# A change to a kernel

A Trainium2 kernel in raw Bass. Each change is traced through the code before it is run; then its result is given, and at the end why.

## The inputs

From the reference program:

~~~python
D_MODEL = 1024
BATCH = 1
SEQ = 512
DEPTH = 1
D_INNER = 2 * D_MODEL
SSD_HEAD_DIM = 64
SSD_HEADS = D_INNER // SSD_HEAD_DIM
SSD_GROUPS = 4
SSD_HEADS_PER_GROUP = SSD_HEADS // SSD_GROUPS
SSD_STATE = 128
CONV_WIDTH = 4
CHUNK = 128
XBC_WIDTH = D_INNER + 2 * SSD_GROUPS * SSD_STATE
DT_MIN = 0.001
DT_MAX = 0.1
POOL_WINDOWS = (2, 4, 8, 16)
POOL_GROUPS = len(POOL_WINDOWS)
POOL_WIDTH = D_MODEL
POOL_GROUP_WIDTH = POOL_WIDTH // POOL_GROUPS
N_BRANCHES = 2
D_FF = 4 * D_MODEL
N_MOD = 6
NORM_EPS = 1e-5
IN_SPLITS = (D_INNER,
             D_INNER + XBC_WIDTH,
             D_INNER + XBC_WIDTH + SSD_HEADS,
             D_INNER + XBC_WIDTH + SSD_HEADS + POOL_WIDTH)
IN_COLS = IN_SPLITS[-1] + N_BRANCHES * D_MODEL
DEPTH_2 = 2
CHUNK_2 = 64
N_META = 16
Q_BLOCK = 128
N_A = max(1, DEPTH_2 // 2)
N_B = DEPTH_2 - N_A
N_HEADS = 8
A_HEAD_DIM = D_MODEL // N_HEADS
A_KV_HEADS = 2
IDX_HEADS = 8
IDX_DIM = 64
TOPK_MAX = 256
A_Q = N_HEADS * A_HEAD_DIM
D_FF_2 = 2816
def setup_inputs(seed=0):
    out = dict(first_inputs(seed))
    for name, value in second_inputs(seed + 1).items():
        if name != "x":
            out[name + "_2"] = value
    return out
def setup_inputs(seed=0):
    import zlib
    import numpy as np
    out = dict(_drawn_inputs(seed))
    spreads = {}
    factors = {'conv_b': 6.65,
     'qn_a_2': 8.0,
     'kn_a_2': 8.0,
     'kn_b_2': 7.225,
     'qn_b_2': 8.0,
     'lam_q1_2': 64.0,
     'lam_k1_2': 64.0,
     'lam_q2_2': 8.0,
     'lam_k2_2': 5.276,
     'conv_b_2': 5.967,
     'subln_b_2': 2.734}
    for name, (base, spread) in spreads.items():
        noise = np.random.default_rng([zlib.crc32(name.encode()), seed]).standard_normal(out[name].shape)
        drawn = base * np.exp(spread * noise) if base else spread * noise
        out[name] = __import__('jax').numpy.asarray(drawn.astype(out[name].dtype))
    for name, factor in factors.items():
        out[name] = (out[name] * factor).astype(out[name].dtype)
    return out
~~~

## The kernel

This version passes the check below. Parts that the changes do not touch are left out, as marked.

~~~python
import math
from contextlib import ExitStack
import numpy as np
import concourse.bass as bass
from concourse import mybir
ALU = mybir.AluOpType
ACT = mybir.ActivationFunctionType
AX_X = mybir.AxisListType.X
F32 = mybir.dt.float32
F32R = mybir.dt.float32r
BF16 = mybir.dt.bfloat16
P = 128
D = 1024
KD = D // P
S = 512
META = 16
T = META + S
# ... lines 18 to 20 left out
REMOVED = -3e38
# ... lines 22 to 35 left out
QH = 8
FF2 = 2816
NF = FF2 // P
# ... lines 39 to 49 left out
PG = -(-NROWS // P)
BASE = 16512
TILE = T * 4
TILE1 = S * 4
A_R = 0
A_HH = A_R + KD * TILE
A_HL = A_HH + KD * TILE
A_RING = A_HL + KD * TILE
A_CONST = A_RING + 6 * 4096
A_MISC = A_CONST + 6464
A_F = A_MISC + 7 * TILE
# ... lines 61 to 82 left out
        self.eng, self.sem, self.n, self.turn = eng, sem, 0, 0
# ... lines 84 to 89 left out
class Linear:
    def __init__(self, plan, groups, src, hi, lo, kts=(8,), cols=P, block1=True, kbase=None):
        self.U0, self.G0 = plan["U"], plan["G"]
        self.groups, self.src, self.hi, self.lo, self.kts, self.cols = groups, src, hi, lo, kts, cols
        self.upg = len(kts)
        self.block1 = block1
        self.kbase = kbase
        self.last = False
        plan["U"] += groups * self.upg
        plan["G"] += groups
def pair_loop(eng, link, lo, hi, body, per=0):
# ... lines 101 to 118 left out
def two_block_program(nc, I, out):
    ctx = ExitStack()
    with ctx:
        sems = {}
        def sem(name):
            if name not in sems:
                sems[name] = ctx.enter_context(nc.semaphore(name))
            return sems[name]
        def at(name, shape, dt, addr):
            return nc.alloc_sbuf_tensor_at(name, shape, dt, offset=BASE + addr)
        PS = ctx.enter_context(nc.psum_tensor("PS", [P, 8, 512], F32))
        def bank(b):
            return PS[:, b, :]
        R = at("resid", [P, KD, T], F32, A_R)
        HH = at("op_hi", [P, KD, T], F32R, A_HH)
        HL = at("op_lo", [P, KD, T], F32R, A_HL)
# ... lines 135 to 145 left out
        small = at("small", [P, 64], F32, A_CONST + 3072 + PG * 512 + 512)
        assert 3072 + PG * 512 + 768 <= 6464
        rs = at("rstd", [P, T], F32, A_MISC)
        sacc = at("sumsq", [P, T], F32, A_MISC + TILE)
        sqt = at("square", [P, T], F32, A_MISC + 2 * TILE)
        et = [at(f"evac{i}", [P, T], F32, A_MISC + (3 + i) * TILE) for i in range(2)]
        vt = [at(f"norm_v{i}", [P, T], F32, A_MISC + (5 + i) * TILE) for i in range(2)]
        def pcol(name, i=0):
            return PC[:, bass.ds(ROWS[name] + i, 1)]
        F = A_F
# ... lines 156 to 197 left out
        A_Q = F + 16896
        pa = at("projA", [P, 17, T], F32, A_Q)
        vtokA = at("v_tokA", [P, 5, 256], F32, A_Q + 17 * TILE)
        wtok = at("wi_tok", [P, 5, 8], F32, A_Q + 17 * TILE + 5120)
        A_T = A_Q + 17 * TILE + 5120 + 160
# ... lines 203 to 206 left out
        rl = [at(f"relu{i}", [P, T], F32, A_T + (5 + i) * TILE) for i in range(2)]
        pr = [at(f"probs{i}", [P, T], F32, A_T + (7 + i) * TILE) for i in range(3)]
        lt = [at(f"rstd_head{i}", [P, T], F32, A_T + (10 + i) * TILE) for i in range(2)]
        kid = at("ki_twice", [P, T], F32, A_T + 12 * TILE)
        pt = [at(f"probsT{i}", [P, 5, P], F32, A_T + 13 * TILE + i * 2560) for i in range(2)]
# ... lines 212 to 217 stand in the diff
        QHl = at("q_op_lo", [P, KD, T], F32R, F + 55808)
        o_tok = at("o_tok", [P, 5, QH, P], F32, F + 72704)
        prB = [[[at(f"probsB{b}{m}{hp}", [P, w], F32, a + (2 * m + hp) * w * 4) for hp in range(2)] for m in range(2)]
               for b, (w, a) in enumerate(((400, F + 93184), (T, F + 99584)))]
        lamr = at("lam_rows", [P, 4, 64], F32, F + 93184)
# ... lines 223 to 241 left out
        plan = {"U": 0, "G": 0}
        def wsrc(w, col0, rows=P):
            v = w.rearrange("(k p) n -> p k n", p=P)
            def src(g, t, par, j, kt, cols):
                return v[:, 8 * j:8 * j + kt, bass.ds(g * P + col0, cols)]
            return src
# ... lines 248 to 271 left out
        L = {}
# ... lines 273 to 278 left out
        L["pw"] = Linear(plan, KD, pool_src, HH, HL, kts=(2,), kbase=lambda g: g // 2 * 2)
        L["bp"] = Linear(plan, KD, wsrc(w_bp, 0), PHh, PHl)
        L["out"] = Linear(plan, KD, wsrc(w_out, 0), HH, HL)
        for half in range(2):
            L[f"up{half}"] = Linear(plan, 16, wsrc(I["w_up"][0], half * 2048), HH, HL)
# ... lines 284 to 294 stand in the diff
        def slot_of(l, t, par, j, ahead=0):
            c = l.U0 + par * l.upg + j + ahead
            return c % 2, t * l.upg + c // 2
        def unit_of(l, t, par, j):
            return t * (2 * l.upg) + (l.U0 + par * l.upg + j)
# ... lines 300 to 302 left out
        def acc_view(l, par, rows=P):
            a = acc_of(l, par)
            return a[0:rows, 0, :] if l.block1 else a[0:rows, :, 0:TH]
        def halves(ap):
            return ap.rearrange("p (a n) -> p a n", a=2)
        def load(sp, l):
            def body(g, t, par):
                for j, kt in enumerate(l.kts):
                    slot, fills = slot_of(l, t, par, j)
                    sp.wait_ge(sem("w_split"), unit_of(l, t, par, j) + 1)
# ... lines 313 to 319 left out
        def split_hi(act, l, t, par, j):
            slot, fills = slot_of(l, t, par, j, 2)
            act.wait_ge(sem(f"w_landed{slot}"), fills * 16 + 16)
            act.wait_ge(sem("units_done"), unit_of(l, t, par, j) + 1)
            act.activation(whi[slot][:], wraw[slot][:], ACT.Copy).then_inc(sem("w_hi_ready"), 1)
        def split_lo(dve, l, t, par, j):
            slot, _ = slot_of(l, t, par, j, 2)
            dve.wait_ge(sem("w_hi_ready"), unit_of(l, t, par, j) + 3)
            dve.tensor_tensor(wlo[slot][:], wraw[slot][:], whi[slot][:].bitcast(F32), ALU.subtract).then_inc(
                sem("w_split"), 1)
        def evac_loop(act, l, evac, after=None, link=None, per=0, first=0, between=None,
                      start=0, stop=None):
            def body(g, t, par, split=True, between=None):
                for j in range(l.upg):
                    if j == l.upg - 1:
                        act.wait_ge(sem("units_done"), unit_of(l, t, par, j) + 1)
                        evac(g, t, par)
                    if split or (par * l.upg + j) < 2 * l.upg - 2:
                        split_hi(act, l, t, par, j)
                    if between and j == l.upg - 1:
                        between(g)
                    if j == l.upg - 1 and after:
                        after(g, t, par)
            n = l.groups - (2 if l.last else 0) if stop is None else stop
            for g in range(first):
                body(g, g // 2, g % 2, between=between)
            pair_loop(act, link, max(first, start), n, body, per)
            if l.last and stop is None:
                for par in range(2):
                    body(n + par, n // 2, par, False)
        def post_loop(dve, l, post=None, link=None, per=0, after=None, first=0, between=None,
                      start=0, stop=None):
            def body(g, t, par, split=True):
                for j in range(l.upg):
                    if j == l.upg - 1 and post:
                        post(g, t, par)
                    if split or (par * l.upg + j) < 2 * l.upg - 2:
                        split_lo(dve, l, t, par, j)
                    if j == l.upg - 1 and after:
                        after(g, t, par)
# ... lines 360 to 366 stand in the diff
                    body(n + par, n // 2, par, False)
        def evacuated(eng, l, t, par):
            eng.wait_ge(sem("evacuated"), t * 2 + (l.G0 + par + 3))
        def products_of(pe, l, t, par, ready=None):
            pe.wait_ge(sem("evacuated"), t * 2 + (l.G0 + par + 1))
# ... lines 372 to 375 left out
            for j, kt in enumerate(l.kts):
                slot, _ = slot_of(l, t, par, j)
                pe.wait_ge(sem("w_split"), unit_of(l, t, par, j) + 3)
# ... lines 379 to 387 left out
                last.then_inc(sem("units_done"), 1)
        def products(pe, l, ready, first=2, between=None):
            if ready:
                if isinstance(ready, str):
                    ready = ("norm_ready", KD * NORM[ready[:2]][1]) if ready[:2] in NORM else (ready, 0)
            first = l.groups if l.kbase else min(first, l.groups)
            for g in range(first):
                products_of(pe, l, g // 2, g % 2, ready if g < 2 or l.kbase else None)
                if between:
                    between(g)
            if l.groups > first:
                pair_loop(pe, None, first, l.groups, lambda g, t, par: products_of(pe, l, t, par))
# ... lines 400 to 404 left out
            pe.wait_ge(sem("sumsq_ready"), count)
# ... lines 406 to 418 left out
        def norm_hi(act, name, c0, hi):
            r0 = KD * NORM[name][1]
            for k in range(KD):
                act.wait_ge(sem("norm_v"), r0 + k + 1)
                act.activation(hi[:, k, c0:T], vt[k % 2][:, c0:T], ACT.Copy).then_inc(sem("norm_hi"), 1)
        def norm_rows(dve, link, name, c0, a, b, hi, lo, own):
# ... lines 425 to 428 left out
            def value(k):
# ... lines 430 to 432 left out
                else:
                    link(dve.scalar_tensor_tensor(vt[k % 2][:, c0:T], R[:, k, c0:T], a(k), rs[:, c0:T], ALU.mult,
                                                  ALU.mult))
                    dve.tensor_scalar(vt[k % 2][:, c0:T], vt[k % 2][:, c0:T], b(k), None, ALU.add).then_inc(
# ... lines 437 to 440 left out
            for k in range(KD):
# ... lines 442 to 446 left out
                dve.wait_ge(sem("norm_hi"), r0 + k + 1)
                dve.tensor_tensor(lo[:, k, c0:T], vt[k % 2][:, c0:T], hi[:, k, c0:T].bitcast(F32),
                                  ALU.subtract).then_inc(sem("norm_ready"), 1)
        def apart(pool):
            pool.wait_ge(sem("eps_set"), 2)
        RSTD = {"n3": 1, "n4": 2, "n5": 3, "n7": 4}
        SCALED, _done = {}, 0
        for _l in ("pa", "kw", "f0u", "f1u"):
            SCALED[_l] = _done
# ... lines 456 to 462 stand in the diff
            dve.scalar_tensor_tensor(lo[:, k, :], R[:, k, :], gain(k), hi[:, k, :].bitcast(F32), ALU.mult,
                                     ALU.subtract).then_inc(sem("norm_ready"), 1)
        def late_root(act, name):
            def between(g):
                if g == 1:
                    norm_root(act, name, 0, EPS2)
            return between
        def late_rstd(dve, name):
            def between(g):
                if g == 1:
                    dve.wait_ge(sem("norm_std"), NORM[name][0] + 1)
                    dve.reciprocal(rs[:, :], rs[:, :]).then_inc(sem("rstd"), 1)
            return between
        def late_sum(pe, name, count):
            def between(g):
                if g == 1:
                    norm_sum(pe, name, 0, count)
            return between
# ... lines 481 to 488 left out
        def attn_gain(k):
            return pcol("ln_attn_g_2", k)
        def times_c(dve, link, n, k0=0, k1=KD):
            u, slot, fill = (ADA_FIRST[n], n, 1) if n < 4 else (n, n % 2, n // 2)
            w, acc = wada[slot], ada_acc[u]
            if k0 == 0:
                dve.wait_ge(sem(f"ada_in{slot}"), 16 * fill)
                link(dve.tensor_scalar(acc[:], w[:, 0, :], small[:, 8:9], None, ALU.mult))
            for k in range(max(k0, 1), k1):
                ins = dve.scalar_tensor_tensor(acc[:], w[:, k, :], small[:, 8 + k:9 + k], acc[:], ALU.mult, ALU.add)
                if k < KD - 1:
# ... lines 500 to 506 stand in the diff
                act.wait_ge(sem("added"), t * 2 + (ADDED[name] + par + 1))
                dst = et[par][:, c0:T] if l.block1 else halves(et[par][:, :])
                scale = 1.0 if gate is None else modc[:, bass.ds(g + gate, 1)]
                act.activation(dst, acc_view(l, par), ACT.Copy, scale=scale).then_inc(sem("evacuated"), 1)
# ... lines 511 to 516 stand in the diff
                if stats:
                    pool.wait_ge(sem("norm_sum"), stats // KD)
                pool.wait_ge(sem("gn_sum"), 4)
                link(pool.memset(sacc[:, c0:T], 0.0))
            def body(g, t, par):
                evacuated(pool, l, t, par)
                apart(pool)
                r = R[:, bass.ds(g, 1), c0:T].rearrange("p o n -> p (o n)")
                e = et[par][:, c0:T]
                if stats is None:
                    pool.tensor_tensor(r, r, e, ALU.add).then_inc(sem("added"), 1)
                else:
                    link(pool.tensor_tensor(e, r, e, ALU.add))
                    squared = link.mark(pool.tensor_tensor(sqt[:, c0:T], e, e, ALU.mult))
                    pool.tensor_copy(r, e).then_inc(sem("added"), 1)
                    pool.wait_ge(link.sem, squared)
                    pool.tensor_tensor(sacc[:, c0:T], sacc[:, c0:T], sqt[:, c0:T], ALU.add).then_inc(
                        sem("sumsq_ready"), 1)
                    pool.wait_ge(sem("sumsq_ready"), t * 2 + (stats + par + 1))
            pair_loop(pool, link, 0, l.groups, body, 4 if stats is not None else 0)
# ... lines 537 to 539 left out
        TT = [(0, META, META, 1)] + [(META + P * j, P, META + P * (j + 1), j + 2) for j in range(NT)]
# ... lines 541 to 552 left out
        def logits(pe, b, i, q, k):
            q0, nq, nk, _ = TT[i]
# ... lines 555 to 605 left out
        O_PARTS = ((0, 0, 272), (1, 272, 256))
        def o_bank(h):
            return 0 if h < 6 else 4 + 2 * (h - 6)
# ... lines 609 to 672 left out
        def _(pool):
# ... lines 674 to 702 left out
                        pool.wait_ge(sem("evacuated"), L["z"].G0 + 4 * g + 6)
# ... lines 704 to 716 left out
                pool.wait_ge(sem("evacuated"), L["u"].G0 + k + 3)
# ... lines 718 to 731 left out
            pool.sem_inc(sem("added"), 2)
# ... lines 733 to 736 left out
                pool.tensor_tensor(z, z, et[par][:, 0:S], ALU.mult).then_inc(sem("added"), 1)
            pair_loop(pool, None, 0, KD, gate_ssd)
            def gate_pool(g, t, par):
# ... lines 740 to 744 left out
                pool.tensor_tensor(z, z, et[par][:, 0:S], ALU.add).then_inc(sem("added"), 1)
            pair_loop(pool, link, 0, KD, gate_pool, 2)
            resid_add(pool, link, "out", L["out"], 0)
            pool.dma_start(oh[:], I["const_onehot"]).then_inc(sem("table_in"), 16)
            pool.dma_start(tab[:], I["rel_table_2"]).then_inc(sem("table_in"), 16)
# ... lines 750 to 755 left out
            for k in range(KD):
                pool.wait_ge(sem("x_normed"), k + 1)
                link(pool.tensor_tensor(sqt[:, :], R[:, k, :], R[:, k, :], ALU.mult))
                pool.tensor_tensor(sacc[:, :], sacc[:, :], sqt[:, :], ALU.add).then_inc(sem("sumsq_ready"), 1)
                pool.wait_ge(sem("sumsq_ready"), 16 + k + 1)
# ... lines 761 to 768 left out
            scale_loop(pool, "pa", "n3", lambda g, par: tile_of(pa, g))
            scale_loop(pool, "kw", "n3", lambda g, par: pa[0:72, 16, :])
            pool.wait_ge(sem("scaled"), SCALED["kw"] + 1)
            pool.dma_start(kid[64:128, :], pa[0:64, 16, :]).then_inc(sem("kid_in"), 16)
            bias_mask(1)
            pool.sem_inc(sem("ms_used"), 2)
            for n, (i, h) in enumerate(combosA):
                if i == 0:
                    continue
                m = n - QH
                q0, nq, nk, _ = TT[i]
# ... lines 780 to 786 stand in the diff
            link(pool.memset(sel_head[64:128, 32:33], 1.0))
# ... lines 788 to 800 stand in the diff
        def _(act):
            for t in range(NT):
                act.dma_start(xin[:, t, :], I["x"][0, t * P:(t + 1) * P, :]).then_inc(sem(f"x_in{t}"), 16)
            act.dma_start(metain[:], I["meta_tokens_2"]).then_inc(sem("meta_in"), 16)
            act.sem_inc(sem("evacuated"), 2)
            act.wait_ge(sem("c_in"), 16)
            act.activation(small[:, 8:16], small[:, 32:40], ACT.Silu).then_inc(sem("c_ready"), 1)
            for t in range(NT):
                act.wait_ge(sem(f"x_in{t}"), 16)
                act.activation(xn[:, t, :], xin[:, t, :], ACT.Square, accum_out=small[:, 24 + t:25 + t]).then_inc(
# ... lines 811 to 813 left out
            act.activation(small[:, 28:32], small[:, 24:28], ACT.Sqrt, scale=1.0 / D, bias=eps_col(EPS1)).then_inc(
                sem("x_std"), 1)
            def turned(k):
                act.wait_ge(sem("x_trans"), k + 1)
                act.activation((R if k < KD else xnT)[:, k % KD, META:T], bank(k % 4), ACT.Copy).then_inc(
# ... lines 819 to 822 left out
            for t in range(NT):
                act.activation(xn[:, t, :], xin[:, t, :], ACT.Copy, scale=small[:, 28 + t:29 + t]).then_inc(
# ... lines 825 to 833 left out
            for u in range(2):
                act.wait_ge(sem(f"w_landed{u}"), 16)
                cn = P if u else L["dt"].cols
                act.activation(whi[u][:, :, 0:cn], wraw[u][:, :, 0:cn], ACT.Copy).then_inc(sem("w_hi_ready"), 1)
# ... lines 838 to 853 left out
                    sem("evacuated"), 1)
            evac_loop(act, L["dt"], dt_in)
            act.wait_ge(sem("evacuated"), L["dt"].G0 + 3)
# ... lines 857 to 878 left out
            evac_loop(act, L["xbc"], conv_in, lambda g, t, par: (g, t, par) != (0, 0, 0) and conv_silu(g, t, par),
                      first=8, between=dt_steps, stop=8)
# ... lines 881 to 906 left out
                act.wait_ge(sem("units_done"), l.U0 + g + 1)
                act.activation(dst, acc_view(l, g % 2), f).then_inc(sem("evacuated"), 1)
# ... lines 909 to 926 left out
            def branch_evac(name):
                def evac(g, t, par):
                    act.wait_ge(sem("added"), t * 2 + (ADDED[name] + par + 1))
                    act.activation(et[par][:, 0:S], acc_view(L[name], par), ACT.Copy).then_inc(sem("evacuated"), 1)
# ... lines 931 to 934 left out
            act.wait_ge(sem("added"), ADDED["bs"] + KD + 2)
            for g in range(KD):
                l = L["pw"]
                act.wait_ge(sem("units_done"), l.U0 + g + 1)
                if g >= 2:
                    act.wait_ge(sem("pw_ready"), g - 1)
                act.activation(et[g % 2][:, 0:S], acc_view(l, g % 2), ACT.Copy,
                               scale=pcol("pool_scale", g)).then_inc(sem("evacuated"), 1)
                act.wait_ge(sem("evacuated"), l.G0 + g + 3)
# ... lines 944 to 946 left out
                act.wait_ge(sem("added"), t * 2 + (ADDED["bp"] + par + 3))
# ... lines 948 to 956 left out
                    act.activation(et[par][:, 0:S], acc_view(l, par), ACT.Relu).then_inc(sem("evacuated"), 1)
# ... lines 958 to 963 left out
                    act.wait_ge(sem("added"), ADDED["down0"] + KD + 2)
# ... lines 965 to 974 left out
                    sem("evacuated"), 1)
# ... lines 976 to 1002 left out
            act.activation(wtok[:, 1:5, :], bank(3)[:, 0:32].rearrange("p (t h) -> p t h", t=4), ACT.Copy,
                           scale=QH ** -0.5).then_inc(sem("vA"), 1)
            def index_relu(i):
                for h in range(QH):
# ... lines 1007 to 1010 left out
                    act.activation(two(rl[m % 2][:, 0:TT[i][2]]), lg_view(4 + 2 * (m % 2), i), ACT.Relu,
                                   scale=64 ** -0.5).then_inc(sem("idx_relu"), 1)
# ... lines 1013 to 1035 left out
            def outA(k):
                i, h = combosA[k]
                q0, nq, _, _ = TT[i]
                act.activation(pa[:, h, q0:q0 + nq], PS[:, 2 + k % 2, 0:nq], ACT.Copy).then_inc(sem("A_o"), 1)
            for n in range(len(combosA) + 2):
                i, h = combosA[n] if n < len(combosA) else (None, None)
                if h == 0 and i > 0:
                    index_relu(i)
# ... lines 1044 to 1053 stand in the diff
                    act.activation(halves(uu[par][:, 2:2 + T]), acc_view(l, par), ACT.Copy).then_inc(
                        sem("evacuated"), 1)
                def gate(g, t, par):
                    if not par:
                        act.wait_ge(sem("ff_conv"), t * 2 + (2 * NF * x + 2))
                        act.activation(cc[0][:, :], cc[0][:, :], ACT.Silu).then_inc(sem("ff_silu"), 1)
                    else:
                        act.wait_ge(sem("ff_v"), t + NF * x)
                        act.activation(tile_of(GH, t - 1), cc[1][:, :], ACT.Copy).then_inc(sem("ff_hi"), 1)
                act.wait_ge(sem("ff_pad"), 2 * x + 2)
                evac_loop(act, l, u_in, first=2, between=late_root(act, name), stop=2)
                evac_loop(act, l, u_in, gate, start=2, stop=4)
# ... lines 1066 to 1075 stand in the diff
                act.wait_ge(sem("units_done"), l.U0 + g + 1)
                src = PS[:, 0:2, 0:TH]
                if n is None:
                    act.activation(halves((sqt if hd else rs)[:, :]), src, ACT.Copy).then_inc(sem("evacuated"), 1)
# ... lines 1080 to 1085 stand in the diff
            def exps(j, b, m):
                act.wait_ge(sem("B_max"), 8 * j + 2 * b + m + 1)
                for i in BATCH[b]:
# ... lines 1089 to 1094 left out
            def probs_out(j, b):
                for hp in range(2):
# ... lines 1097 to 1102 left out
                    ins = act.activation(flat[:, 0:n], PS[:, 2 + hp, 0:n], ACT.Copy)
                    if b == 3:
                        ins = act.activation(ptB[hp][0:META, 4, :], PS[0:META, 4 + hp, 0:P], ACT.Copy)
                    ins.then_inc(sem("B_pt"), 1)
            def heads_out(j, b):
                for hp in range(2):
                    h = 2 * j + hp
                    act.wait_ge(sem("B_pv"), turn_no(j, b, hp) + 1)
                    for i in BATCH[b]:
# ... lines 1112 to 1117 left out
                        act.activation(junk[0:nq, :], pvB(i, hp), ACT.Square, accum_out=stats[0:nq, c:c + 1]).then_inc(
                            sem("B_o"), 1)
            def values_out(j):
                for hd in range(2):
                    act.wait_ge(sem("vB_trans"), 2 * j + hd + 1)
                    for t in range(4):
                        act.activation(vtok[:, t, hd, :], PS[:, 2 + hd, t * P:(t + 1) * P], ACT.Copy,
                                       scale=r_tok[:, t:t + 1])
                    act.activation(vtok[0:META, 4, hd, :], PS[0:META, 6 + hd, 0:P], ACT.Copy,
                                   scale=r_tok[0:META, 4:5]).then_inc(sem("vB"), 1)
# ... lines 1128 to 1134 stand in the diff
                project_out(g)
                if g == 1:
                    act.wait_ge(sem("norm_sum"), NORM["n5"][0] + 1)
                    act.wait_ge(sem("B_set"), 2)
                    act.activation(r_tok[0:META, 4:5], PS[0:META, 6, 140:141], ACT.Sqrt, scale=1.0 / D,
# ... lines 1140 to 1143 left out
            act.activation(small[:, 20:22], small[:, 18:20], ACT.Exp).then_inc(sem("B_std"), 1)
            for j in range(4):
# ... lines 1146 to 1155 left out
                else:
                    act.wait_ge(sem("rstd"), RSTD["n5"])
# ... lines 1158 to 1176 left out
            probs_out(3, 3)
            heads_out(3, 3)
            act.wait_ge(sem("B_var"), 7)
# ... lines 1180 to 1187 stand in the diff
                act.activation(otok[:, t, :].rearrange("p (a n) -> p a n", a=2), PS[:, b:b + 2, :], ACT.Copy).then_inc(
                    sem("out_ready"), 1)
        @block.tensor
        def _(pe):
# ... lines 1192 to 1383 left out
            def index_scores(n, i, h):
                if h == 0 and i > 0:
                    pe.wait_ge(sem("A_max"), n)
                    for hh in range(QH):
# ... lines 1388 to 1391 left out
                        k = (kid if hh % 2 else pa[:, 16, :])[up_:up_ + 64, :]
                        logits(pe, 4 + 2 * (m % 2), i, pa[up_:up_ + 64, 12 + hh // 2, :], k).then_inc(sem("idx_ps"), 1)
                    pe.wait_ge(sem("idx_relu"), i * QH)
            attend("A", combosA, 1, lambda h, m: pa[:, h, :], lambda h, m: pa[:, 8 + h // 4, :],
# ... lines 1396 to 1402 stand in the diff
                _, n, _ = qkv_tile(g)
                hi, lo, base = (HH, HL, NORM["n5"][1]) if n is None or n < 2 else (QHh, QHl, NORM["n6"][1])
                slot = (l.U0 + g) % 2
                pe.wait_ge(sem("evacuated"), l.G0 + g + 2)
# ... lines 1407 to 1415 left out
                last.then_inc(sem("units_done"), 1)
            def head_squares(j):
                pe.wait_ge(sem("evacuated"), L["qkv"].G0 + 6 * j + 6)
                if j:
                    pe.wait_ge(sem("B_o"), o_count(j - 1, 1, 0))
                else:
                    pe.wait_ge(sem("rstd"), RSTD["n5"])
# ... lines 1423 to 1429 left out
            def logitsB(j, b, m):
# ... lines 1431 to 1437 left out
                for i in BATCH[b]:
                    q0, nq, _, _ = TT[i]
                    parts = [lgB_parts(b, i, hp) for hp in range(2)]
                    for a in range(len(parts[0])):
                        for hp in range(2):
                            rows = slice(64 * hp, 64 * hp + 64)
                            dst, c0, cn = parts[hp][a]
# ... lines 1445 to 1482 left out
            def turn_values(j):
                pe.wait_ge(sem("evacuated"), L["qkv"].G0 + 6 * j + 8)
# ... lines 1485 to 1493 left out
            def turn_head(h):
                pe.wait_ge(sem("oB_v"), h + 1)
                if h < 6:
                    pe.wait_ge(sem("oB_ready"), h) if h else pe.wait_ge(sem("evacuated"), L["qkv"].G0 + 26)
                for i in range(NT + 1):
                    q0, nq, _, _ = TT[i]
                    a, c0, _ = O_PARTS[0 if i < 3 else 1]
                    last = pe.transpose(PS[:, o_bank(h) + a, q0 - c0:q0 - c0 + nq], o_tok[0:nq, i, h, :],
                                        ident[0:nq, 0:nq])
                last.then_inc(sem("oB_tr"), 1)
# ... lines 1504 to 1510 stand in the diff
                                  sacc[:, 132 * q4:132 * q4 + 132], start=(q4 == 0), stop=(q4 == 3))
                    for t in range(5):
                        n = META if t == 4 else P
                        last = pe.matmul(PS[0:n, 6, 136 + t:137 + t], sacc[:, t * P:t * P + n], ones[:, 0:1],
# ... lines 1515 to 1541 left out
            heads(3, 2)
            turn_probs(3, 3)
            heads(3, 3)
            for h in (6, 7):
# ... lines 1546 to 1552 stand in the diff
                if t >= 2:
                    pe.wait_ge(sem("out_ready"), t - 1)
                for k in range(KD):
                    last = pe.transpose(PS[:, 4 + 2 * (t % 2) + k // 4, (k % 4) * P:(k % 4 + 1) * P],
                                        R[:, k, META + t * P:META + (t + 1) * P], ident)
                last.then_inc(sem("out_trans"), 1)
        @block.vector
        def _(dve):
# ... lines 1561 to 1569 left out
            dve.reciprocal(small[:, 28:32], small[:, 28:32]).then_inc(sem("x_rstd"), 1)
            for n in range(1, 4):
                times_c(dve, link, n)
            for u in range(2):
                dve.wait_ge(sem("w_hi_ready"), u + 1)
                cn = P if u else L["dt"].cols
                dve.tensor_tensor(wlo[u][:, :, 0:cn], wraw[u][:, :, 0:cn], whi[u][:, :, 0:cn].bitcast(F32),
                                  ALU.subtract).then_inc(sem("w_split"), 1)
# ... lines 1578 to 1581 left out
            dve.scalar_tensor_tensor(aff[:, 0:8], modc[:, 8:16], 1.0, PC[:, r:r + 8], ALU.add, ALU.mult).then_inc(
# ... lines 1583 to 1585 left out
            for k in range(KD + 1):
                if k < KD:
                    dve.tensor_scalar(xnT[:, k, META:T], xnT[:, k, META:T], aff[:, k:k + 1], modc[:, k:k + 1], ALU.mult,
                                      ALU.add).then_inc(sem("h_v"), 1)
# ... lines 1590 to 1736 left out
                                             rs[:, META:T], ALU.mult, ALU.mult).then_inc(sem("x_normed"), 1)
# ... lines 1738 to 1780 left out
            def row_max(tag, n, i, m, maps, p, b, mask, free, mxs):
# ... lines 1782 to 1785 left out
                ins = dve.tensor_tensor_reduce(two(p[0:nq, 0:nk]), lg_view(b, i), two(mask), 1.0, REMOVED, ALU.add,
                                               ALU.max, mxs(n, m, 0)[0:nq, :])
                if free:
                    ins.then_inc(sem("ms_used"), 1)
# ... lines 1790 to 1796 left out
            for n in range(len(combosA) + 1):
# ... lines 1798 to 1804 left out
                if n < len(combosA):
# ... lines 1806 to 1811 left out
                        mask = msb[(n - QH) % 2][:, 0:nk]
                    else:
                        mask = bias_of(h, 0)
# ... lines 1815 to 1830 stand in the diff
                    if not par:
                        dve.wait_ge(sem("ff_pad"), 2 * x + 2)
                    u, c = uu[par], cc[par]
                    def w(k):
                        return pcol("conv_w_2", t + ((x * 3 + k) * 2 * NF + par * NF))
                    link(dve.tensor_scalar(c[:, :], u[:, 2:2 + T], w(2), pcol("conv_b_2", t + (x * 2 * NF + par * NF)),
                                           ALU.mult, ALU.add))
                    link(dve.scalar_tensor_tensor(c[:, :], u[:, 1:1 + T], w(1), c[:, :], ALU.mult, ALU.add))
                    dve.scalar_tensor_tensor(c[:, :], u[:, 0:T], w(0), c[:, :], ALU.mult, ALU.add).then_inc(
                        sem("ff_conv"), 1)
                def gated(t, par):
                    if not par:
                        dve.wait_ge(sem("ff_silu"), t + NF * x)
                        dve.wait_ge(sem("ff_conv"), t * 2 + (2 * NF * x + 2))
                        dve.tensor_tensor(cc[1][:, :], cc[0][:, :], cc[1][:, :], ALU.mult).then_inc(sem("ff_v"), 1)
                    else:
                        dve.wait_ge(sem("ff_hi"), t + NF * x)
                        dve.tensor_tensor(tile_of(GL, t - 1), cc[1][:, :], tile_of(GH[:].bitcast(F32), t - 1),
                                          ALU.subtract).then_inc(sem("ff_ready"), 1)
                def gated_conv2(g, t, par):
                    gated(t, par)
                    dve.wait_ge(sem("ff_ready" if par else "ff_v"), t + NF * x)
                    conv2(g, t, par)
                for g in range(2):
                    split_lo(dve, l, 0, g, 0)
                late_rstd(dve, name)(1)
                for g in range(2):
                    conv2(g, 0, g)
# ... lines 1859 to 1868 stand in the diff
                split_lo(dve, L["qkv"], g // 2, g % 2, 0)
            def lambda_sums():
                dve.wait_ge(sem("lam_in"), 64)
                for a in range(2):
                    ins = dve.tensor_tensor_reduce(lamr[:, 2 * a, :], lamr[:, 2 * a, :], lamr[:, 2 * a + 1, :], 1.0, 0.0,
                                                   ALU.mult, ALU.add, small[:, 18 + a:19 + a])
                    if a:
                        ins.then_inc(sem("B_var"), 1)
                    else:
                        link(ins)
            def row_maxes(j, b, m):
                for hp in range(2):
# ... lines 1881 to 1884 left out
                    for i in BATCH[b]:
# ... lines 1886 to 1888 left out
                        if b < 3:
                            ins = dve.tensor_tensor_reduce(p, lgB_view(b, i, hp), bias, 1.0, REMOVED, ALU.add, ALU.max,
                                                           stats[0:nq, c:c + 1])
                        else:
                            ins = dve.tensor_tensor_reduce(two(p), lgB_view(b, i, hp), two(bias), 1.0, REMOVED,
# ... lines 1894 to 1899 left out
            def probs(j, b):
# ... lines 1901 to 1910 left out
                for hp in range(2):
                    for i in BATCH[b]:
# ... lines 1913 to 1915 left out
                        ins = dve.scalar_tensor_tensor(p, prB_of(b, i, 1, hp), stats[0:nq, d:d + 1], p, ALU.mult, ALU.add)
                    ins.then_inc(sem("B_p"), 1)
            def o_vars(c0, c1, after):
# ... lines 1919 to 1922 left out
                dve.scalar_tensor_tensor(v, ss, 1.0 / P, v, ALU.mult, ALU.add).then_inc(sem("B_var"), 1)
            def o_rstd(c0, c1, n):
                dve.wait_ge(sem("B_std"), n)
                link(dve.reciprocal(o_var[:, c0:c1], o_var[:, c0:c1]))
            def o_scaled(h):
                r = o_var[:, 5 * h:5 * h + 5].unsqueeze(2).to_broadcast([P, 5, P])
                dve.tensor_tensor(o_tok[:, :, h, :], o_tok[:, :, h, :], r, ALU.mult).then_inc(sem("oB_v"), 1)
# ... lines 1930 to 1937 stand in the diff
                if g == 1:
                    dve.wait_ge(sem("norm_std"), NORM["n5"][0] + 1)
                    link(dve.tensor_scalar(eps_ms[:], PS[0:32, 6, 0:132], EPS2 / D, EPS2 * EPS2, ALU.mult, ALU.add))
# ... lines 1941 to 1946 left out
            for j in range(4):
                more = j < 3
                dve.wait_ge(sem("B_hs"), j + 1)
                dve.scalar_tensor_tensor(head_ms[:], PS[0:32, 6, 0:132], 1.0 / 64, eps_ms[:], ALU.mult,
                                         ALU.add).then_inc(sem("B_var"), 1)
# ... lines 1952 to 1983 left out
            o_vars(30, 40, 40)
            o_rstd(30, 40, 7)
            for h in (6, 7):
# ... lines 1987 to 1993 stand in the diff
        "norm_final_w", "meta_tokens_2", "rel_table_2", "ln_attn_g_2", "ln_ffn_g_2", "w_in_a_2", "w_o_a_2", "qn_a_2",
        "kn_a_2", "kv_norm_g_2", "w_kv_b_2", "kn_b_2", "w_q_b_2", "qn_b_2", "lam_q1_2", "lam_k1_2", "lam_q2_2",
        "lam_k2_2", "subln_b_2", "w_o_b_2", "w_up_2", "conv_w_2", "conv_b_2", "w_down_2"]
# ... lines 1997 to 2012 left out
~~~

## The check

Each version is built for the chip and then run in the instruction-level simulator with its race detector on. The run must end, and the outputs must be finite and agree with the reference within bounds. A version can fail by a data race, a semaphore race, a deadlock, NaN or inf, wrong values, a read of memory that it has not written, or a refusal by the build. The simulator fills memory that was never written with NaN and refuses most reads of bytes that still belong to an earlier tile.

## Change 1, to the kernel above

~~~diff
--- before.py
+++ after.py
@@ -212,6 +212,9 @@
         top8 = at("top8", [P, 8], F32, A_T + 13 * TILE + 5120)
         mx = at("maxes", [P, 3, 4], F32, A_T + 13 * TILE + 5152)
         assert A_T + 13 * TILE + 5216 <= 212800
+        OAh = at("o_hi", [P, KD, T], F32R, A_T)
+        OAl = at("o_lo", [P, KD, T], F32R, A_T + KD * TILE)
+        assert A_T + 2 * KD * TILE <= F + 2 * NF * TILE
         pbt = at("projB", [P, 8, T], F32, F + 16896)
         vtok = at("v_tokB", [P, 5, 2, P], F32, F + 33792)
         QHh = at("q_op_hi", [P, KD, T], F32R, F + 38912)
@@ -284,11 +287,11 @@
             L[f"down{half}"] = Linear(plan, KD, down_src(I["w_down"][0], half * 16), FH, FL, kts=(8, 8))
         L["pa"] = Linear(plan, 16, wsrc(I["w_in_a_2"][0], 0), HH, HL, block1=False)
         L["kw"] = Linear(plan, 1, wsrc(I["w_in_a_2"][0], 2048), HH, HL, cols=72, block1=False)
-        L["oa"] = Linear(plan, KD, wsrc(I["w_o_a_2"][0], 0), HH, HL, block1=False)
+        L["oa"] = Linear(plan, KD, wsrc(I["w_o_a_2"][0], 0), OAh, OAl, block1=False)
         L["f0u"] = Linear(plan, 2 * NF, up2_src(I["w_up_2"][0]), HH, HL, block1=False)
         L["f0d"] = Linear(plan, KD, down_src(I["w_down_2"][0], 0), GH, GL, kts=(8, 8, 6), block1=False)
         L["qkv"] = Linear(plan, 24, lambda g, t, par, j, kt, cols: qkv_src(g), None, None, block1=False)
-        L["ob"] = Linear(plan, KD, wsrc(I["w_o_b_2"][0], 0), HH, HL, block1=False)
+        L["ob"] = Linear(plan, KD, wsrc(I["w_o_b_2"][0], 0), QHh, QHl, block1=False)
         L["f1u"] = Linear(plan, 2 * NF, up2_src(I["w_up_2"][1]), HH, HL, block1=False)
         L["f1d"] = Linear(plan, KD, down_src(I["w_down_2"][1], 0), GH, GL, kts=(8, 8, 6), block1=False)
         L["f1d"].last = True
@@ -360,7 +363,8 @@
             n = l.groups - (2 if l.last else 0) if stop is None else stop
             for g in range(first):
                 body(g, g // 2, g % 2)
-                between(g)
+                if between:
+                    between(g)
             pair_loop(dve, link, max(first, start), n, body, per)
             if l.last and stop is None:
                 for par in range(2):
@@ -456,7 +460,7 @@
             _done += L[_l].groups
         def gained_hi(act, name, gain, hi, arrived):
             for k in range(KD):
-                act.wait_ge(sem(arrived[0]), arrived[1] + k)
+                act.wait_ge(sem(arrived[0]), arrived[1] + (k if arrived[0] == "x_normed" else 0))
                 act.activation(hi[:, k, :], R[:, k, :], ACT.Copy, scale=gain(k)).then_inc(sem("norm_hi"), 1)
         def gained_lo(dve, name, gain, hi, lo, k):
             dve.wait_ge(sem("norm_hi"), KD * NORM[name][1] + k + 1)
@@ -500,7 +504,7 @@
                     link(ins)
                 else:
                     ins.then_inc(sem("ada_acc"), 1)
-        ADDED = {name: KD * n for n, name in enumerate(("bs", "bp", "out", "down0", "down1", "oa", "f0d", "ob", "f1d"))}
+        ADDED = {name: KD * n for n, name in enumerate(("bs", "bp", "out", "down0", "down1", "f1d"))}
         def resid_evac(act, name, l, gate=None):
             c0 = META if l.block1 else 0
             def evac(g, t, par):
@@ -511,6 +515,34 @@
             evac_loop(act, l, evac)
         def added(name):
             return "added", ADDED[name] + 3
+        SUMS = {"n4": (24, 0), "n5": (31, KD), "n7": (38, 2 * KD)}
+        def resid_hi(act, name, l, gain):
+            s0 = SUMS[name][0]
+            def evac(g, t, par):
+                act.wait_ge(sem("evacuated"), l.G0 + g + 3)
+                act.activation(HH[:, g, :], R[:, g, :], ACT.Copy, scale=gain(g)).then_inc(sem("norm_hi"), 1)
+                if g >= 3:
+                    act.wait_ge(sem("sumsq_ready"), s0 + g - 2)
+                act.activation((sacc if g == 0 else et[g % 2])[:, :], R[:, g, :], ACT.Square).then_inc(
+                    sem("resid_sq"), 1)
+            evac_loop(act, l, evac, first=KD)
+        def resid_lo(dve, name, l, gain):
+            def post(g, t, par):
+                r = halves(R[:, g, :])
+                dve.wait_ge(sem("units_done"), unit_of(l, t, par, l.upg - 1) + 1)
+                dve.tensor_tensor(r, r, acc_view(l, par), ALU.add).then_inc(sem("evacuated"), 1)
+                gained_lo(dve, name, gain, HH, HL, g)
+            post_loop(dve, l, post, first=KD)
+        def resid_sum(pool, name):
+            s0, q0 = SUMS[name]
+            for g in range(1, KD):
+                pool.wait_ge(sem("resid_sq"), q0 + g + 1)
+                pool.tensor_tensor(sacc[:, :], sacc[:, :], et[g % 2][:, :], ALU.add).then_inc(sem("sumsq_ready"), 1)
+                pool.wait_ge(sem("sumsq_ready"), s0 + g)
+        def ffn_gain(x):
+            return lambda k: pcol("ln_ffn_g_2", x * KD + k)
+        def kv_gain(k):
+            return pcol("kv_norm_g_2", k)
         def resid_add(pool, link, name, l, stats=None):
             c0 = META if l.block1 else 0
             if stats is not None:
@@ -780,7 +812,7 @@
                 pool.wait_ge(sem("selected"), i)
                 pool.wait_ge(sem("ms_used"), m + 1)
                 pool.tensor_tensor(msb[m % 2][:, 0:nk], bias_of(h, i), selm[:, 0:nk], ALU.add).then_inc(sem("ms_ready"), 1)
-            resid_add(pool, link, "oa", L["oa"], 24)
+            resid_sum(pool, "n4")
             link(pool.memset(stats[:], 1.0))
             link(pool.memset(sel_head[:], 0.0))
             link(pool.memset(sel_head[0:64, 31:32], 1.0))
@@ -788,13 +820,13 @@
             link(pool.memset(sel_all[:], 0.0))
             pool.memset(sel_all[:, 24:32], 1.0).then_inc(sem("B_set"), 1)
             scale_loop(pool, "f0u", "n4", lambda g, par: uu[par][:, 2:2 + T])
-            resid_add(pool, link, "f0d", L["f0d"], 32)
+            resid_sum(pool, "n5")
             pool.memset(o_tok[:, 0, :, :], 0.0).then_inc(sem("B_set"), 1)
             for r, name in enumerate(("lam_q1_2", "lam_k1_2", "lam_q2_2", "lam_k2_2")):
                 pool.dma_start(lamr[:, r, :], I[name].to_broadcast([P, 64])).then_inc(sem("lam_in"), 16)
             bias_back()
             bias_mask(2)
-            resid_add(pool, link, "ob", L["ob"], 40)
+            resid_sum(pool, "n7")
             scale_loop(pool, "f1u", "n7", lambda g, par: uu[par][:, 2:2 + T])
             resid_add(pool, link, "f1d", L["f1d"])
         @block.scalar
@@ -1044,10 +1076,9 @@
                 att_act("A", n, i, h, lambda n, m: pr[n % 3], pt, lambda n, m, c: mx[:, n % 3, c:c + 1], 1, outA)
             for k in range(KD):
                 act.wait_ge(sem("A_o"), len(combosA))
-                act.activation(HH[:, k, :], pa[:, k, :], ACT.Copy).then_inc(sem("oA_hi"), 1)
-            resid_evac(act, "oa", L["oa"])
-            def feed_forward(x, name, before):
-                gained_hi(act, name, lambda k: pcol("ln_ffn_g_2", x * KD + k), HH, added(before))
+                act.activation(OAh[:, k, :], pa[:, k, :], ACT.Copy).then_inc(sem("oA_hi"), 1)
+            resid_hi(act, "n4", L["oa"], ffn_gain(0))
+            def feed_forward(x, name):
                 l = L[f"f{x}u"]
                 def u_in(g, t, par):
                     act.wait_ge(sem("ff_conv"), t * 2 + (2 * NF * x + par + 1))
@@ -1066,10 +1097,12 @@
                 evac_loop(act, l, u_in, gate, start=4)
                 for par in range(2):
                     gate(None, NF, par)
-                resid_evac(act, f"f{x}d", L[f"f{x}d"])
-            feed_forward(0, "n4", "oa")
-            gained_hi(act, "n5", lambda k: pcol("kv_norm_g_2", k), HH, added("f0d"))
-            gained_hi(act, "n6", lambda k: attn_gain(KD + k), QHh, added("f0d"))
+                if x:
+                    resid_evac(act, "f1d", L["f1d"])
+                else:
+                    resid_hi(act, "n5", L["f0d"], kv_gain)
+            feed_forward(0, "n4")
+            gained_hi(act, "n6", lambda k: attn_gain(KD + k), QHh, ("evacuated", L["f0d"].G0 + KD + 2))
             def project_out(g):
                 l = L["qkv"]
                 j, n, hd = qkv_tile(g)
@@ -1080,6 +1113,8 @@
                 else:
                     if j:
                         act.wait_ge(sem("B_hn"), 4 * j)
+                    else:
+                        act.wait_ge(sem("sumsq_ready"), 38)
                     act.activation(halves(pbt[:, 4 * (j % 2) + n, :]), src, ACT.Copy)
                     act.activation(halves(sqB[n][:, :]), src, ACT.Square).then_inc(sem("evacuated"), 1)
                 split_hi(act, l, g // 2, g % 2, 0)
@@ -1128,7 +1163,7 @@
             def head_hi(h):
                 act.wait_ge(sem("oB_tr"), h + 1)
                 for a, c0, cn in O_PARTS:
-                    ins = act.activation(HH[:, h, c0:c0 + cn], PS[:, o_bank(h) + a, 0:cn], ACT.Copy,
+                    ins = act.activation(QHh[:, h, c0:c0 + cn], PS[:, o_bank(h) + a, 0:cn], ACT.Copy,
                                          scale=small[:, 4:5])
                 ins.then_inc(sem("oB_hi"), 1)
             for g in range(4):
@@ -1180,8 +1215,8 @@
             act.activation(o_var[:, 30:40], o_var[:, 30:40], ACT.Sqrt).then_inc(sem("B_std"), 1)
             for h in (6, 7):
                 head_hi(h)
-            resid_evac(act, "ob", L["ob"])
-            feed_forward(1, "n7", "ob")
+            resid_hi(act, "n7", L["ob"], ffn_gain(1))
+            feed_forward(1, "n7")
             for t in range(NT):
                 b = 4 + 2 * (t % 2)
                 act.wait_ge(sem("out_trans"), t + 1)
@@ -1396,7 +1431,7 @@
                    lambda h, t: vtokA[:, t, (h // 4) * P:(h // 4 + 1) * P], lambda n: pr[n % 3], pt, index_scores)
             pe.wait_ge(sem("A_o"), len(combosA))
             products(pe, L["oa"], "oA_ready")
-            products(pe, L["f0u"], "n4_ready", between=late_sum(pe, "n4", 32))
+            products(pe, L["f0u"], "n4_ready", between=late_sum(pe, "n4", 31))
             products(pe, L["f0d"], ("ff_ready", 0))
             def project(g):
                 l = L["qkv"]
@@ -1504,7 +1539,7 @@
             for g in range(4):
                 project(g)
                 if g == 1:
-                    pe.wait_ge(sem("sumsq_ready"), 40)
+                    pe.wait_ge(sem("sumsq_ready"), 38)
                     pe.wait_ge(sem("B_set"), 1)
                     for q4 in range(4):
                         pe.matmul(PS[0:32, 6, 0:132], sel_all[:, 24 - 8 * q4:56 - 8 * q4],
@@ -1546,7 +1581,7 @@
                 turn_head(h)
             pe.wait_ge(sem("oB_ready"), 6)
             products(pe, L["ob"], "oB_ready")
-            products(pe, L["f1u"], "n7_ready", between=late_sum(pe, "n7", 48))
+            products(pe, L["f1u"], "n7_ready", between=late_sum(pe, "n7", 45))
             products(pe, L["f1d"], ("ff_ready", NF))
             for t in range(NT):
                 pe.wait_ge(sem("added"), ADDED["f1d"] + KD + 2)
@@ -1815,16 +1850,14 @@
                     row_max("A", n, i, 0, 1, pr[n % 3], 4 + 2 * (n % 2), mask, i > 0, mxa)
             for k in range(KD):
                 dve.wait_ge(sem("oA_hi"), k + 1)
-                dve.tensor_tensor(HL[:, k, :], pa[:, k, :], HH[:, k, :].bitcast(F32), ALU.subtract).then_inc(
+                dve.tensor_tensor(OAl[:, k, :], pa[:, k, :], OAh[:, k, :].bitcast(F32), ALU.subtract).then_inc(
                     sem("oA_ready"), 1)
-            post_loop(dve, L["oa"])
+            resid_lo(dve, "n4", L["oa"], ffn_gain(0))
             def feed_forward(x, name):
                 for b in range(2):
                     dve.memset(uu[b][:, 0:2], 0.0).then_inc(sem("ff_pad"), 1)
                 if not x:
                     dve.sem_inc(sem("ff_conv"), 2)
-                for k in range(KD):
-                    gained_lo(dve, name, lambda k: pcol("ln_ffn_g_2", x * KD + k), HH, HL, k)
                 l = L[f"f{x}u"]
                 def conv2(g, t, par):
                     dve.wait_ge(sem("scaled"), t * 2 + (SCALED[f"f{x}u"] + par + 1))
@@ -1859,10 +1892,11 @@
                 post_loop(dve, l, None, link, 4, after=gated_conv2, start=2)
                 for par in range(2):
                     gated(NF, par)
-                post_loop(dve, L[f"f{x}d"])
+                if x:
+                    post_loop(dve, L["f1d"])
+                else:
+                    resid_lo(dve, "n5", L["f0d"], kv_gain)
             feed_forward(0, "n4")
-            for k in range(KD):
-                gained_lo(dve, "n5", lambda k: pcol("kv_norm_g_2", k), HH, HL, k)
             for k in range(KD):
                 gained_lo(dve, "n6", lambda k: attn_gain(KD + k), QHh, QHl, k)
             def split_next(g):
@@ -1930,8 +1964,8 @@
             def head_lo(h):
                 dve.wait_ge(sem("oB_hi"), h + 1)
                 for a, c0, cn in O_PARTS:
-                    ins = dve.scalar_tensor_tensor(HL[:, h, c0:c0 + cn], PS[:, o_bank(h) + a, 0:cn], small[:, 4:5],
-                                                   HH[:, h, c0:c0 + cn].bitcast(F32), ALU.mult, ALU.subtract)
+                    ins = dve.scalar_tensor_tensor(QHl[:, h, c0:c0 + cn], PS[:, o_bank(h) + a, 0:cn], small[:, 4:5],
+                                                   QHh[:, h, c0:c0 + cn].bitcast(F32), ALU.mult, ALU.subtract)
                 ins.then_inc(sem("oB_ready"), 1)
             for g in range(4):
                 split_next(g)
@@ -1987,7 +2021,7 @@
                 o_scaled(h)
             for h in (6, 7):
                 head_lo(h)
-            post_loop(dve, L["ob"])
+            resid_lo(dve, "n7", L["ob"], ffn_gain(1))
             feed_forward(1, "n7")
 _INS = ["x", "c", "w_ada", "b_ada", "norm_mix_w", "w_in", "conv_w", "conv_b", "dt_bias", "a_log", "d_skip",
         "ssd_norm_w", "w_branch_ssd", "pool_w", "pool_scale", "w_branch_pool", "w_out", "norm_mlp_w", "w_up", "w_down",
~~~

### Trace

1. The hunks in order.
- New views OAh and OAl at A_T, 8·TILE each.
- `oa` takes its operand from OAh/OAl, `ob` from QHh/QHl.
- `post_loop` guards `between`.
- `gained_hi` adds k only for "x_normed".
- ADDED loses oa, f0d and ob.
- New SUMS, `resid_hi` (ACT: HH, sacc/et squares, resid_sq), `resid_lo` (DVE: R += PSUM, evacuated, HL) and `resid_sum` (Pool: sacc).
- Pool swaps three `resid_add` calls for `resid_sum`.
- ACT, PE and DVE follow: attention output goes to OAh/OAl, heads to QHh/QHl, sums become 31, 38 and 45, and project_out gains a wait.

2. Space for OAh/OAl. TILE is 528·4 = 2112. A_T = F+16896+35904+5280 = F+58080, and 16 tiles end at F+91872. The assert bound is 44·2112 = F+92928, so it holds. F is 96512, far below the limit.

3. Which live data do the new views overlay? rl, pr, lt, kid, pt, top8 and mx, plus names in left-out lines 203 to 206. ACT writes OAh after `act.wait_ge(sem("A_o"), len(combosA))`. That count needs every output copy, hence every value product, hence the transposes that read pr, and the row maxima (DVE) that read mask tiles after Pool's ms_ready. kid and rl belong to index scores consumed still earlier. DVE writes OAl k after oA_hi k+1. pa ends below A_T, so the sources survive. PE reads after oA_ready. No unordered access shows.

4. When are OAh/OAl overwritten? GH and GL tiles are written in the gates of f0u, after f0u units complete; PE finishes matmuls in program order as the Trainium skill's TensorE page states, so all `oa` products are done by then.

5. `resid_lo` at g=0 for oa. DVE waits units_done, adds PSUM to R (one PSUM input, fp32, [P,2,264] against halves of R) and increments evacuated. The semaphore starts at 2, so group g leaves it at G0+g+3, exactly what `act.wait_ge(sem("evacuated"), l.G0 + g + 3)` asks. ACT writes HH[:, g] and increments norm_hi; `gained_lo` waits KD·r+g+1, then reads R and HH. DVE's read of its own fresh R is thus fenced through ACT. At g=7 the counts are G0+10 and KD·r+8.

6. Can ACT and DVE lock each other? For f0d, upg=3: at j=0 and 1 ACT does `split_hi` and DVE follows with `split_lo`; at j=2 ACT enters evac and waits for DVE's add, which needs only units_done. ACT then issues norm_hi and the square before `split_hi`; DVE takes norm_hi and then w_hi_ready. From g=3 ACT also waits on Pool, which needs only resid_sq from earlier squares. No cycle appears. With `first=KD`, both loops unroll eight groups and call `pair_loop` with an empty range 8 to 8; xbc already makes that call on ACT with first=8, stop=8. The body of `pair_loop` is left out.

7. Sum counts. The x_normed loop ends at 16+8 = 24. `resid_sum` adds g=1..7, seven increments: 24 to 31, 31 to 38, 38 to 45. PE waits 31, 38 and 45. Match. resid_sq gives 8 per stage: offsets 0, 8, 16. Pool at g=1 waits q0+2, so both the sacc square and the et[1] square have landed; at g=7 it waits q0+8.

8. Reuse of et. At g=3 ACT rewrites et[1], last read by Pool's add of g=1, which yields s0+1; the wait is s0+g-2 = s0+1. At g=7, s0+5 covers the add of g=5. At g=1 and 2, Pool's earlier reads belong to an earlier stage whose sum ACT has already passed through norm_sum. Pool's chained adds to sacc each wait on their own count. ACT's first write of sacc in n5 follows late_root of n4; in n7 it follows the norm_sum wait at qkv g=1. Ordered.

9. Does qkv disturb unread et tiles? Where sqB lies is left out; the added `act.wait_ge(sem("sumsq_ready"), 38)` before the first square finishes Pool's n5 reads. Pool reaches 38 without anything from qkv, so the wait cannot hang.

10. evacuated now has two incrementers. Is a wait able to be met by either? Moving from f0u to f0d, DVE's first increment follows f0d units_done, whose operand needs the last f0u tile through ff_ready, hence ACT's last increment. From qkv to ob, oB_ready follows all 24 evacuations. Back to ACT (f0u, qkv, f1u), ACT has itself waited for DVE's last increment. Attention separates kw from oa. All ordered.

11. QHh/QHl as the ob operand. Is the n6 operand still read when heads arrive? The first `turn_head(0)` waits evacuated G0+26, the count of all 24 qkv groups, so projections are complete before head_hi(0). QHl ends at F+72704, where o_tok starts. `head_lo` reads QHh under the same name, and products use QHh/QHl. HH is free for n7: its n5 reads ended with qkv.

12. R hazards. DVE rewrites R in f0d after ACT's n4 reads (its squares precede w_hi and norm work that DVE waits on). n6 waits `("evacuated", L["f0d"].G0 + KD + 2)` = G0+10 for every k, correct since the last add gives G0+10. DVE rewrites R in ob after n6's norm_hi. In f1d Pool writes R after resid_sq 24 and after ACT's evacuation.

13. Removed waits on Pool. `pool.memset(o_tok...)` overlays GL; `resid_sum("n5")` ends on the resid_sq of g=7, issued after the last f0d unit, so PE has finished reading GL. The stats memsets likewise follow the last oa square.

14. ADDED["f1d"] is now 40: the five Pool stages give 42 with the start value 2, ACT's first wait is 41, and PE's final wait is 50 = 42+8. et in f1d was last read before sumsq_ready 45, which ACT passed through norm_sum. Matched.

15. Weighing. No count, address or ordering is found to break. The riskiest new access is ACT's squares into et and sacc beside Pool's adds; `act.wait_ge(sem("sumsq_ready"), s0 + g - 2)` and the wait for 38 close it. What remains is the left-out aliases of sqB and the first five tiles at A_T. The forecast is that the version passes.

Verdict before the run: it passes the check (chance of passing: 83 in 100).

### Result

The version passed the check. It also gave the right result on a Trainium2 chip.

## Why change 1 passed

A near version failed with a data race:

~~~text
RaceCondition: Single-core race (core 0)
WRITE(evac0_69) without proper synchronization with prior op READ(evac0_69) which is Pool instruction #361, but this WRITE is only synchronized with Pool instructions through #360.
Prior Instruction I-1735 :  PL TensorTensor wait:S[resid_sq]>=15 out=[dt.float32@sumsq_67_set:[[528, 128], [1, 528]]] in=[dt.float32@sumsq_67_set:[[528, 128], [1, 528]], dt.float32@evac0_69_set:[[528, 128], [1, 528]]] op=AluOpType.add  update:S[sumsq_ready]++1
[cut]
~~~

From that version to this one:

~~~diff
--- before.py
+++ after.py
@@ -1114,4 +1114,6 @@
                     if j:
                         act.wait_ge(sem("B_hn"), 4 * j)
+                    else:
+                        act.wait_ge(sem("sumsq_ready"), 38)
                     act.activation(halves(pbt[:, 4 * (j % 2) + n, :]), src, ACT.Copy)
                     act.activation(halves(sqB[n][:, :]), src, ACT.Square).then_inc(sem("evacuated"), 1)
~~~

The weakest place is the reuse of the two `et` tiles when the program moves from the `f0d` residual to the qkv projection. `resid_hi` writes squares into `et[g % 2]` and `resid_sum` on Pool reads them. Inside the loop ACT waits `sumsq_ready` at `s0 + g - 2`; for "n5", g=7 gives 31+5 = 36, which covers the adds through g=5. The adds of g=6 and g=7 (values 37 and 38) are still open when ACT leaves the loop.

The near version lacks the wait in `project_out`. Its message names Pool's `I-1735` with `wait:S[resid_sq]>=15`. With q0 = 8, `q0 + g + 1` = 15 means g=6, which reads `et[0]`, named evac0. The write is ordered only through #360, one short of #361, as the count of 36 predicts.

The cut message does not print the writer. It is likely the qkv square into `sqB[n]`, whose definition is left out. The passing version adds `act.wait_ge(sem("sumsq_ready"), 38)` for j = 0, before that square, so both adds have finished. The rule comes from the message and the code: a write on one engine must be ordered after the last read of those bytes on another, here by a wait for a count that includes the last reader.

The trace in hindsight. Steps 8 and 9 decided it: step 8 counted the in-loop waits, and step 9 named the added wait for 38 as what finishes Pool's n5 reads. Step 9 rested on the left-out definition of `sqB`; the near version's message now shows evac0 being overwritten while Pool's g=6 add may still read it, which makes the alias likely.

Step 6 is false in "which needs only resid_sq from earlier squares": `resid_sum` also waits `sumsq_ready` at `s0 + g`. Pool's own add raises that count, so the finding of no cycle stands.

Steps 3, 6 and 13 leaned on left-out lines (names at A_T, the body of `pair_loop`, the place of GL). The pass and the chip result show no failure there.

To carry over. When a square-and-sum loop moves to a two-tile ring with a lagging wait, count how many reads the last in-loop wait leaves open, and find the wait that covers them before the next writer of those tiles, including a writer under another name.
